# A change to a kernel

A Trainium2 kernel in Tile. Each change is traced through the code before it is run; then its result is given, and at the end why.

## The inputs

From the reference program:

~~~python
D_MODEL = 1024
BATCH = 1
SEQ = 512
DEPTH = 2
CTX_LEN = 256
GRID_W = 64
N_EVEN = (DEPTH + 1) // 2
N_ODD = DEPTH // 2
EPS = 1e-6
M_HEADS = 4
M_HEAD_DIM = D_MODEL // M_HEADS
M_WIDTH = M_HEADS * M_HEAD_DIM
M_CHUNK = 128
M_CONV = 3
P_WINDOWS = (2, 4, 8, 16)
P_GROUPS = len(P_WINDOWS)
P_GROUP_DIM = D_MODEL // P_GROUPS
P_WIDTH = P_GROUPS * P_GROUP_DIM
AB_WIDTH = M_WIDTH + P_WIDTH
N_GATE = 4 * M_HEADS
GATE_OFF = 5 * M_WIDTH + 2 * P_WIDTH
AB_IN = GATE_OFF + N_GATE
A_HEADS = 16
A_KV_HEADS = 4
A_GROUP = A_HEADS // A_KV_HEADS
A_HEAD_DIM = D_MODEL // A_HEADS
A_WIDTH = A_HEADS * A_HEAD_DIM
A_KV_WIDTH = A_KV_HEADS * A_HEAD_DIM
A_WINDOW = 128
A_BLOCK = 128
A_BAND = A_BLOCK + 2 * A_WINDOW
ROPE_BASE = 10000.0
C_IN = 2 * A_WIDTH + 2 * A_KV_WIDTH
kernel_name = 'hybrid_mlstm_pool_swa_diffusion_trunk'
f32 = jnp.float32
_drawn_inputs = setup_inputs
def setup_inputs(seed: int = 0) -> dict:
    key = jax.random.key(seed)
    ks = jax.random.split(key, 20)
    nrm = lambda k, shape, s: jax.random.normal(k, shape, f32) * s
    kg = jax.random.split(ks[9], 2)
    i_bias = nrm(kg[0], (N_EVEN, 2, M_HEADS), 0.1)
    f_bias = jnp.linspace(3.0, 6.0, M_HEADS, dtype=f32) + nrm(kg[1], (N_EVEN, 2, M_HEADS), 0.1)
    return {
        'x': nrm(ks[0], (BATCH, SEQ, D_MODEL), 1.0),
        'c': nrm(ks[1], (BATCH, D_MODEL), 1.0),
        'ctx': nrm(ks[2], (BATCH, CTX_LEN, D_MODEL), 1.0),
        'c_ctx': nrm(ks[3], (D_MODEL,), 1.0),
        'w_mod': nrm(ks[4], (DEPTH, D_MODEL, 3 * D_MODEL), 0.5 * D_MODEL ** -0.5),
        'b_mod': nrm(ks[5], (DEPTH, 3 * D_MODEL), 0.01),
        'g_pre': 1.0 + nrm(ks[6], (DEPTH, D_MODEL), 0.02),
        'g_post': 1.0 + nrm(ks[7], (DEPTH, D_MODEL), 0.02),
        'ab_w_in': nrm(ks[8], (N_EVEN, D_MODEL, AB_IN), D_MODEL ** -0.5),
        'ab_b_gate': jnp.stack([i_bias, f_bias], axis=2).reshape(N_EVEN, N_GATE),
        'ab_conv': nrm(ks[10], (N_EVEN, M_CONV, 2 * M_WIDTH), M_CONV ** -0.5),
        'ab_mnorm': 1.0 + nrm(ks[11], (N_EVEN, M_WIDTH), 0.02),
        'ab_pool_w': nrm(ks[12], (N_EVEN, P_GROUPS, P_GROUP_DIM, P_GROUP_DIM), P_GROUP_DIM ** -0.5),
        'ab_pool_scale': 1.0 + nrm(ks[13], (N_EVEN, P_WIDTH), 0.02),
        'ab_w_out': nrm(ks[14], (N_EVEN, AB_WIDTH, D_MODEL), AB_WIDTH ** -0.5),
        'c_w_in': nrm(ks[15], (N_ODD, D_MODEL, C_IN), D_MODEL ** -0.5),
        'c_sink': nrm(ks[16], (N_ODD, A_HEADS), 1.0),
        'c_w_out': nrm(ks[17], (N_ODD, A_WIDTH, D_MODEL), A_WIDTH ** -0.5),
    }
def setup_inputs(seed=0):
    import zlib
    import numpy as np
    out = dict(_drawn_inputs(seed))
    spreads = {}
    factors = {'g_pre': 3.705, 'g_post': 7.055, 'ab_mnorm': 22.064, 'ab_pool_scale': 8.0, 'c_sink': 64.0}
    for name, (base, spread) in spreads.items():
        noise = np.random.default_rng([zlib.crc32(name.encode()), seed]).standard_normal(out[name].shape)
        drawn = base * np.exp(spread * noise) if base else spread * noise
        out[name] = __import__('jax').numpy.asarray(drawn.astype(out[name].dtype))
    for name, factor in factors.items():
        out[name] = (out[name] * factor).astype(out[name].dtype)
    return out
~~~

## The kernel

This version passes the check below. Parts that the changes do not touch are left out, as marked.

~~~python
from contextlib import ExitStack
import numpy as np
import concourse.bass as bass
import concourse.tile as tile
from concourse import mybir
from concourse.masks import make_identity
from concourse._compat import with_exitstack
F32 = mybir.dt.float32
F32R = mybir.dt.float32r
AF = mybir.ActivationFunctionType
ALU = mybir.AluOpType
AX = mybir.AxisListType
PSUM = bass.MemoryType.PSUM
DRAM = bass.MemoryType.DRAM
P = 128
D = 1024
KT = D // P
NX = 512
NC = 256
T = NX + NC
NT = T // P
H = 4
DH = 256
NGATE = 16
# ... lines 25 to 36 stand in the diff
WRING = 3
W1 = 1
FIRST = 3
WMB = 4
SQ = ()
PAUSE = 0
OPAUSE = 0
RATE = 2.2
ORATE = 1.5
ORATE0 = 1.5
OD = 0
SWITCH = 11
TRQ = 4
PRE = 0
NE = 2
WS1 = 3
WR1 = 6
ORD = '00 01 02 03 10 11 12 13 20 21 22 30 23 31 32 33'
EF = 4
TRT = 't'
RP = 2
LAG = 1
EARLY = 0
RG = ''
OGG = 3
OHG = 1
WOHI = 'aa'
SLOT = 6.3
SLOT3 = 4.2
T1 = 5.8
T2 = 1.5
MARK = (3, 0)
SEQ = 'k01 v01 x5 s3 k2 v2 t x4 k5 t v5 t x3 k4 t v4 k3 t v3 t'
# ... lines 70 to 85 left out
C1 = 0
# ... lines 87 to 99 left out
def tile_trunk(ctx: ExitStack, tc: tile.TileContext, x, c, ctx_in, c_ctx, w_mod, b_mod, g_pre, g_post,
               w_in, b_gate, conv_w, mnorm, pool_w, pool_scale, w_out, c_w_in, c_sink, c_w_out,
               w_mod_t, w_mod_0, win_c, cwin_c, vecs, inv_cnt, cos_t, sin_t, out):
    nc = tc.nc
    V, S, G, PE, SY = nc.vector, nc.scalar, nc.gpsimd, nc.tensor, nc.sync
    x2 = x[0]
    ctx2 = ctx_in[0]
    src_tiles = [x2[i * P:(i + 1) * P, :] for i in range(4)] + [ctx2[i * P:(i + 1) * P, :] for i in range(2)]
    cst = ctx.enter_context(tc.tile_pool(name="cst", bufs=1))
    dram = ctx.enter_context(tc.tile_pool(name="dram", bufs=1, space=DRAM))
    ident = cst.tile([P, P], F32, name="ident")
    make_identity(nc, ident)
    eps_c = cst.tile([P, 1], F32, name="eps_c")
    G.memset(eps_c, EPS)
    mhalf = cst.tile([P, 8], F32, name="mhalf")
    G.memset(mhalf, -0.5)
    one_c = cst.tile([P, 1], F32, name="one_c")
    G.memset(one_c, 1.0)
# ... lines 118 to 120 left out
    G.memset(ones, 1.0)
    def split(src, hi, lo, hi_eng="a", lo_eng=None):
        if hi_eng == "a":
            S.copy(hi, src)
        elif hi_eng == "g":
            G.tensor_copy(hi, src)
        else:
            V.tensor_copy(hi, src)
        (lo_eng or V).tensor_tensor(lo, src, f32(hi), op=ALU.subtract)
    def ko(ins):
        tc.keep_in_program_order(ins)
    def rstd_from(ssq, n, width, pool, name):
        r = pool.tile([P, width], F32, tag="rs_" + name, name="rs_" + name)
        G.tensor_scalar(r, ssq, 1.0 / n, EPS, op0=ALU.mult, op1=ALU.add)
        r2 = pool.tile([P, width], F32, tag="rr_" + name, name="rr_" + name)
        G.tensor_tensor(r2, r, mhalf[:, 0:width], op=ALU.pow)
# ... lines 137 to 139 left out
    A = [cst.tile([P, KT, 2], F32, name=f"A{l}") for l in range(2)]
    Bm = [cst.tile([P, KT, 2], F32, name=f"B{l}") for l in range(2)]
# ... lines 142 to 147 left out
    def mod_ab(l, kt, sh, sc):
        V.tensor_scalar(A[l][:, kt, :], sc, b1[l][:, kt:kt + 1], cv[:, CGP[l] + kt:CGP[l] + kt + 1],
                        op0=ALU.add, op1=ALU.mult)
        V.tensor_scalar(Bm[l][:, kt, :], sh, cv[:, CBM[l] + kt:CBM[l] + kt + 1], None, op0=ALU.add)
    l0 = ctx.enter_context(ExitStack())
    hp_pool = l0.enter_context(tc.tile_pool(name="hT", bufs=1, reuse_waits="tile"))
    hhi = [hp_pool.tile([P, T], F32R, name=f"hhi{k}") for k in range(KT)]
    hlo = [hp_pool.tile([P, T], F32R, name=f"hlo{k}") for k in range(KT)]
    wp = l0.enter_context(tc.tile_pool(name="wp", bufs=6, reuse_waits="tile"))
    pacc = l0.enter_context(tc.tile_pool(name="pacc", bufs=2, space=PSUM, reuse_waits="tile"))
    pmisc = l0.enter_context(tc.tile_pool(name="pmisc", bufs=1, space=PSUM, reuse_waits="tile"))
    KH = KT // 2
    WG = 256 + NGATE
    def load_q(src, col0, nm, pool=None, lo_eng=None, his=None, los=None, parts=range(4), width=256, pin=False):
        his, los = [] if his is None else his, [] if los is None else los
        for i in parts:
            ws = wp.tile([P, 2, 256], F32, tag="ws", name=f"ws_{nm}{i}", bufs=WSB if width == WG else WS1)
            pl, sfx = (wp, "") if pool is None else (pool, f"{nm}{i}")
            hi = pl.tile([P, 2, width], F32R, tag="whi" + sfx, name=f"whi_{nm}{i}")
            lo = pl.tile([P, 2, width], F32R, tag="wlo" + sfx, name=f"wlo_{nm}{i}")
            d = SY.dma_start(ws.rearrange("p k c -> p (k c)"), src[col0 // 256, i])
            if pin:
                ko(d)
                later.append((ws, hi[:, :, 0:256], lo[:, :, 0:256]))
            else:
                split(ws, hi[:, :, 0:256], lo[:, :, 0:256], lo_eng=lo_eng)
            his.append(hi)
            los.append(lo)
        return his, los
    def new_acc(nm):
        return pacc.tile([P, 1024], F32, tag="acc", name="acc_" + nm)
    QO, KO, VO, OO, ZO, UO, GO = 0, D, 2 * D, 3 * D, 4 * D, 5 * D, 6 * D
    win = w_in[0]
    OFF = {"q": QO, "k": KO, "v": VO, "o": OO, "z": ZO, "u": UO, "g": GO}
# ... lines 182 to 187 left out
    def split_next():
        ws, hi, lo = later.pop(0)
        ko((G.tensor_copy if SPE[0] == "g" else S.copy)(hi, ws))
        ko((G if SPE[1] == "g" else V).tensor_tensor(lo, ws, f32(hi), op=ALU.subtract))
    def load0(c_, parts, pin=False):
        if c_ < len(chunks0):
            kind, h = chunks0[c_]
            loaded0.setdefault(c_, ([], []))
            load_q(win_c, OFF[kind] + h * DH, f"{kind}{h}", None, None, *loaded0[c_], parts, WG, pin)
            if c_ == 0:
                for i in parts:
                    split(wg[:, 2 * i:2 * i + 2, :], *(w_[i][:, :, 256:WG] for w_ in loaded0[0]))
    def dense_units():
        for c_, (kind, h) in enumerate(chunks0):
            load0(c_ + 1, (0, 1))
# ... lines 203 to 210 left out
            cols = WG if wide else 256
            held = []
            for gi, grp in enumerate(groups):
                if wide and gi == 0:
                    acc = pmisc.tile([P, 1024], F32, tag="qk", name="acc_v04")
                else:
                    acc = new_acc(f"{kind}{h}{gi}")
# ... lines 218 to 220 left out
                for j, k in units:
                    if by_row:
                        ts_ = slice(grp[j] * P, (grp[j] + 1) * P)
                        for i, (hx, ww) in enumerate(((hhi, hi), (hhi, lo), (hlo, hi))):
                            ko(PE.matmul(acc[:, j, 0:cols], hx[k][:, ts_], ww[k // 2][:, k % 2, 0:cols],
                                         start=(k == 0 and i == 0), stop=(k == KT - 1 and i == 2)))
                    else:
                        sl = slice(grp * P, (grp + 1) * P)
                        for i, (ww, hx) in enumerate(((hi, hhi), (hi, hlo), (lo, hhi))):
                            for a, b in ((0, NX), (NX, T)):
                                ko(PE.matmul(acc[:, a:b], ww[k // 2][:, k % 2, sl], hx[k][:, a:b],
                                             start=(k == 0 and i == 0), stop=(k == KT - 1 and i == 2)))
                    if (j, k) in (units[-7], units[-5]) and gi == len(groups) - 1:
                        load0(c_ + 1, (2 if (j, k) == units[-7] else 3,))
                    if not by_row or k % 2:
                        yield 0.64 if by_row else 0.96
                held.append((kind, h, grp, acc))
# ... lines 238 to 243 left out
            done0.add((kind, h))
    stream0 = dense_units()
    owed = [0.0]
    def run(us):
        owed[0] += us
        while owed[0] > 0:
            d = next(stream0, None)
            if d is None:
                owed[0] = 0.0
                break
            owed[0] -= d
    def upto(kind, h, each=None):
        spent = 0.0
        while (kind, h) not in done0:
            spent += 0.96
            if each and spent > SK:
                spent = 0.0
                each()
            if next(stream0, None) is None:
                break
        owed[0] = 0.0
    with ExitStack() as st0:
        sp = st0.enter_context(tc.tile_pool(name="start", bufs=1, reuse_waits="tile"))
        vr1 = sp.tile([16, P], F32, name="vr1")
        vr2 = sp.tile([P, P], F32, name="vr2")
        SY.dma_start(vr1, vecs[0:16, :])
        wmod0 = []
        def load_mod0(kt):
            halves = []
            for j in range(2):
                wst = sp.tile([P, KH, 2 * P], F32, tag="wmod", name=f"wmod0_{kt}{j}", bufs=2 * WRING)
                n = KH * 2 * P
# ... lines 276 to 288 stand in the diff
            ko(SY.dma_start(wg, win[:, GATE:GATE + NGATE].rearrange("(k p) c -> p k c", p=P)))
            ko(SY.dma_start(bgb, b_gate[0:1, :].to_broadcast([P, NGATE])))
# ... lines 291 to 296 stand in the diff
        V.scalar_tensor_tensor(t1, th, 1.0, cv[:, 0:16], op0=ALU.add, op1=ALU.mult)
        V.tensor_scalar(cs.rearrange("p w k -> p (w k)"), t1, 0.5, None, op0=ALU.mult)
        c4 = sp.tile([P, KT, P], F32R, name="c4")
        c4f = sp.tile([P, KT, P], F32, name="c4f")
        G.memset(c4f, 0.0)
        chh = sp.tile([P, KT, 2], F32R, name="chh")
        csk = cs.rearrange("p w k -> p k w")
        V.tensor_copy(chh, csk)
        V.tensor_copy(c4f[:, :, 0:2], csk)
        V.tensor_tensor(c4f[:, :, 2:4], csk, f32(chh), op=ALU.subtract)
# ... lines 307 to 319 stand in the diff
        def mod_hi(kt, j):
            wmh = sp.tile([P, KH, 2 * P], F32R, tag="wmh", name=f"wmh{kt}{j}", bufs=WMB)
            ko((G.tensor_copy if (kt + j) % 8 in HIG else S.copy)(wmh, wmod0[kt][j]))
            wms[kt, j] = [wmh]
        def mod_lo(kt, j):
            wml = sp.tile([P, KH, 2 * P], F32R, tag="wml", name=f"wml{kt}{j}", bufs=WMB)
            ko(V.tensor_tensor(wml, wmod0[kt][j], f32(wms[kt, j][0]), op=ALU.subtract))
            wms[kt, j].append(wml)
        def mod_mm(kt):
            psm = psms[kt] = pmisc.tile([P, 512], F32, tag=("hp", "tp")[kt % 2], name=f"psm{kt}")
            for j in range(2):
                for k in range(KH):
                    if kt < NATIVE:
                        ko(PE.matmul(psm[0:2, 0:256], cs[:, :, KH * j + k], wmod0[kt][j][:, k, :],
                                     start=(j == 0 and k == 0), stop=(j == 1 and k == KH - 1)))
                        continue
                    for i, ww in enumerate(wms[kt, j]):
                        ko(PE.matmul(psm[:, 0:256], c4[:, KH * j + k, :], ww[:, k, :],
                                     start=(j == 0 and k == 0 and i == 0), stop=(j == 1 and k == KH - 1 and i == 1)))
        def mod_rows(kt):
            rsb = rsbs[kt] = sp.tile([4, 256], F32, tag="rsb", name=f"rsb{kt}", bufs=2)
            nr = 2 if kt < NATIVE else 4
            ko(V.tensor_copy(rsb[0:nr], psms[kt][0:nr, 0:256]))
        def mod_cols(kt):
            nr = 2 if kt < NATIVE else 4
            psm = psms[kt]
            for w in range(2):
                ko(PE.matmul(psm[:, 256 + 2 * w:258 + 2 * w], rsbs[kt][0:nr, w * P:(w + 1) * P], sel[0:nr], start=True,
                             stop=True))
            mod_ab(0, kt, psm[:, 256:258], psm[:, 258:260])
        def norm_x(t):
            junk = sp.tile([P, D], mybir.dt.bfloat16, tag="junk", name=f"junk{t}", bufs=1)
            ssq = sp.tile([P, 1], F32, tag="ssq", name=f"ssq{t}", bufs=3)
            if t in SQ:
                ko(V.scalar_tensor_tensor(junk, xs[t], 1.0, xs[t], op0=ALU.mult, op1=ALU.mult, accum_out=ssq))
            else:
                ko(S.activation(junk, xs[t], AF.Square, accum_out=ssq))
            r = rstd_from(ssq, D, 1, sp, f"x{t}")
            return lambda: ko(V.tensor_scalar(xs[t], xs[t], r, None, op0=ALU.mult))
        def turn_x(t):
            pt = pmisc.tile([P, 1024], F32, tag="qk", name=f"xT{t}") if t % 2 else new_acc(f"xT{t}")
            for kt in range(KT):
                ko(PE.transpose(pt[:, kt * P:(kt + 1) * P], xs[t][:, kt * P:(kt + 1) * P], ident))
            return pt.rearrange("p (k q) -> p k q", q=P)
        def keep_x(t, pt):
# ... lines 365 to 392 stand in the diff
            V.tensor_scalar(b1[l], cv[:, CBM[l] + KT:CBM[l] + 2 * KT], 1.0, None, op0=ALU.add)
        V.tensor_scalar(mn4, cv[:, CMN:CMN + KT], 0.25, None, op0=ALU.mult)
        V.tensor_scalar(ps2, cv[:, CPS:CPS + KT], 0.5, None, op0=ALU.mult)
# ... lines 396 to 461 stand in the diff
        while later:
            split_next()
    marks = {}
    ggd = [dram.tile([1, D], F32, name=f"ggd{i}") for i in range(3)]
    ysp = [dram.tile([P, T], F32, name=f"ysp{i}") for i in range(16)]
    with ExitStack() as sth:
        hd = sth.enter_context(tc.tile_pool(name="heads", bufs=1, reuse_waits="tile"))
        cvp = sth.enter_context(tc.tile_pool(name="cvp", bufs=2, reuse_waits="tile"))
        def conv_block(acc, ci, dsth, dstl, nm):
            t1 = cvp.tile([P, T], F32, tag="cv1", name="cv1_" + nm, bufs=2)
            S.activation(t1, acc[:, 0:T], AF.Copy, scale=kcw[:, 16 + ci:17 + ci])
            for a, b_ in ((0, NX), (NX, T)):
                V.scalar_tensor_tensor(t1[:, a + 1:b_], acc[:, a:b_ - 1], kcw[:, ci:ci + 1], t1[:, a + 1:b_],
                                       op0=ALU.mult, op1=ALU.add)
                V.scalar_tensor_tensor(t1[:, a:b_ - 1], acc[:, a + 1:b_], kcw[:, 32 + ci:33 + ci], t1[:, a:b_ - 1],
                                       op0=ALU.mult, op1=ALU.add)
            split(t1, dsth, dstl)
        def qk_tiles(nm, h, m):
            hi = hd.tile([P, T], F32R, tag=f"{nm}h{m}", name=f"{nm}h{h}{m}")
            lo = hd.tile([P, T], F32R, tag=f"{nm}l{m}", name=f"{nm}l{h}{m}")
            return hi, lo
        qk, vt, ot_, zt_ = {}, {}, {}, {}
        def evict_qk(kind, h, m, acc):
            qk[kind, h, m] = qk_tiles(kind, h, m)
            conv_block(acc, (0 if kind == "q" else 8) + 2 * h + m, *qk[kind, h, m], f"{kind}{h}{m}")
        def evict_v(kind, h, tiles, acc):
            if h not in vt:
                vt[h] = [hd.tile([P, NT, DH], F32R, tag=f"v{s_}", name=f"v{s_}{h}", bufs=2) for s_ in "hl"]
            n, t0 = len(tiles), tiles[0]
            if h == 0:
                V.tensor_tensor(gtok[:, t0:t0 + n, :], acc[:, 0:n, 256:WG],
                                bgb.unsqueeze(1).to_broadcast([P, n, NGATE]), op=ALU.add)
            split(acc[:, 0:n, 0:256], vt[h][0][:, t0:t0 + n, :], vt[h][1][:, t0:t0 + n, :])
        def evict_oz(kind, h, tiles, acc):
            d = ot_ if kind == "o" else zt_
            if h not in d:
                d[h] = at.tile([P, NT, DH], F32, tag=f"{kind}t", name=f"{kind}t{h}", bufs=1)
            n, t0 = len(tiles), tiles[0]
            tv = d[h][:, t0:t0 + n, :]
            S.activation(tv, acc[:, 0:n, :], AF.Tanh, scale=0.5)
# ... lines 502 to 507 left out
        bias_d = gp.tile([P, NT, 2, H], F32, name="bias_d")
        bias_a = gp.tile([P, NT, 2, H], F32, name="bias_a")
        bias_f = gp.tile([P, NT, 2, H], F32, name="bias_f")
        em = gp.tile([P, NT, 2, H], F32, name="em")
        qv = gp.tile([P, NT, 2, H], F32, name="qv")
        msk = [gp.tile([P, P], F32, name=f"msk{d}") for d in range(2)]
        for d in range(2):
            G.memset(msk[d], BIG_POS)
            G.affine_select(msk[d], msk[d], pattern=[[-1 if d == 0 else 1, P]], compare_op=ALU.is_ge, fill=NEG,
                            base=0, channel_multiplier=1 if d == 0 else -1)
        with ExitStack() as stg:
            gt = stg.enter_context(tc.tile_pool(name="gtmp", bufs=1, reuse_waits="tile"))
            tri = [gt.tile([P, P], F32, name=f"tri{d}") for d in range(2)]
            for d in range(2):
                G.affine_select(tri[d], ones, pattern=[[1 if d == 0 else -1, P]], compare_op=ALU.is_ge, fill=0.0,
                                base=0, channel_multiplier=-1 if d == 0 else 1)
            gtok = gt.tile([P, NT, NGATE], F32, name="gtok")
            pads = [gt.tile([P, NT, 2, 64], F32, name=f"pad{w}") for w in range(2)]
            for w in range(2):
                G.memset(pads[w], 0.0)
            upto("v", 0)
            gv = gtok.rearrange("p t (d w h) -> p t d w h", d=2, w=2)
            nt_ = gt.tile([P, NT, NGATE], F32, name="nt")
# ... lines 531 to 534 left out
            lf = gt.tile([P, NT, 2, H], F32, name="lf")
            li = gt.tile([P, NT, 2, H], F32, name="li")
            V.tensor_copy(li, gv[:, :, :, 0, :])
            V.scalar_tensor_tensor(lf, gv[:, :, :, 1, :], 0.0, nv[:, :, :, 1, :], op0=ALU.min, op1=ALU.subtract)
            for w, src in enumerate((li, lf)):
                G.tensor_copy(pads[w][:, :, :, 0:H], src)
            mrow = [gt.tile([H, T], F32, name=f"mrow{d}") for d in range(2)]
            run(GG[0])
            for t0, t1 in ((4, 6), (0, 4)):
                rows = pmisc.tile([P, 1024], F32, tag="qk", name=f"tg{t0}")
                for w in range(2):
                    for t in range(t0, t1):
                        ko(PE.transpose(rows[:, 512 * w + (t - t0) * P:512 * w + (t - t0 + 1) * P],
                                        pads[w][:, t].rearrange("p d r -> p (d r)"), ident))
                n = (t1 - t0) * P
                lrow = gt.tile([P, 512], F32, tag="lrow", name=f"lrow{t0}", bufs=1)
                S.copy(lrow[:, 0:n], rows[:, 512:512 + n])
                for d in range(2):
                    ps_ = slice(64 * d, 64 * d + H)
                    order = slice(None, None, -1 if d else 1)
                    first = 0.0 if t0 else mrow[d][:, NX:NX + 1] if d else mrow[d][:, T - 1:T]
# ... lines 556 to 558 left out
            W8 = NT * 8
            pc = pmisc.tile([P, 512], F32, tag="hp", name="pc")
            lff = lf.rearrange("p t d h -> p (t d h)")
            for i, m in enumerate((tri[0], tri[1], ones)):
                ko(PE.matmul(pc[:, i * W8:(i + 1) * W8], m, lff, start=True, stop=True))
# ... lines 564 to 573 left out
            pm = pmisc.tile([P, 512], F32, tag="hp", name="pm")
            pmv = pm[:, 0:W8].rearrange("p (t d h) -> p t d h", d=2, h=H)
            run(GG[2])
            for t in range(NT):
                for d in range(2):
                    ko(PE.transpose(pmv[:, t, d, :], mrow[d][:, t * P:(t + 1) * P], ident[0:H, 0:H]))
            mc = gt.tile([P, NT, 2, H], F32, name="mc")
# ... lines 581 to 596 left out
            pq_ = pmisc.tile([P, 512], F32, tag="hp", name="pq_")
            run(GG[3])
            ko(PE.transpose(pq_[0:W8, 0:P], qv.rearrange("p t d h -> p (t d h)"), ident))
            qrow = gt.tile([W8, P], F32, name="qrow")
            V.tensor_copy(qrow, pq_[0:W8, 0:P])
            qdr = dram.tile([NT, 2, H, P], F32, name="qdr")
            SY.dma_start(qdr.rearrange("t d h s -> (t d h) s"), qrow)
        at = sth.enter_context(tc.tile_pool(name="attn", bufs=2, reuse_waits="tile"))
        ssqh = gp.tile([P, NT], F32, name="ssqh")
        mp = sth.enter_context(tc.tile_pool(name="mp", bufs=2, reuse_waits="tile"))
        csb = mp.tile([P, 2, D], F32, name="csb", bufs=1)
        SY.dma_start(csb[:, 0, :], c[0:1, :].to_broadcast([P, D]))
        SY.dma_start(csb[:, 1, :], c_ctx.unsqueeze(0).to_broadcast([P, D]))
        for i in range(4):
            w_, hs_ = i // 2, slice((i % 2) * 512, (i % 2) * 512 + 512)
            cth = mp.tile([P, 512], F32, tag="mjk", name=f"cth{i}", bufs=1)
            S.activation(cth, csb[:, w_, hs_], AF.Tanh, scale=0.5)
# ... lines 614 to 616 left out
        def mods1(kt, ops):
            def item(which, hf):
                wst = mp.tile([P, 512], F32, tag="wmt", name=f"wmt{kt}{which}{hf}", bufs=WB)
                r0 = which * D + kt * P
                SY.dma_start(wst, w_mod_t[r0:r0 + P, hf * 512:hf * 512 + 512])
# ... lines 622 to 630 left out
        def gate_half(l, w, n, ops):
            nm = f"{l}{w}{n}"
            cols = slice(2 * D + n * 512, 2 * D + n * 512 + 512)
            acc = []
            def item(k):
                wst = mp.tile([P, 512], F32, tag="wmt", name=f"wmg{nm}{k}", bufs=WB)
                SY.dma_start(wst, w_mod[l][k * P:(k + 1) * P, cols])
                yield
                if k == 0:
                    acc.append(mp.tile([P, 512], F32, tag="macc", name="macc" + nm, bufs=1))
                    G.memset(acc[0], 0.0)
                    SY.dma_start(acc[0][0:1, :], b_mod[l:l + 1, cols])
                ko(V.scalar_tensor_tensor(acc[0], wst, cs[:, w, k:k + 1], acc[0], op0=ALU.mult, op1=ALU.add))
            def last():
                gpb = mp.tile([P, 512], F32, tag="wmt", name=f"gpb{nm}", bufs=WB)
                SY.dma_start(gpb, g_post[l:l + 1, n * 512:n * 512 + 512].to_broadcast([P, 512]))
                yield
                yield
                pg_ = pmisc.tile([P, 512], F32, tag="hp", name=f"pgm{nm}")
                ko(PE.matmul(pg_, ones, acc[0], start=True, stop=True))
                V.tensor_tensor(acc[0], pg_, gpb, op=ALU.mult)
                SY.dma_start(ggd[1 if l == 1 else 2 * w][:, n * 512:n * 512 + 512], acc[0][0:1, :])
# ... lines 653 to 655 left out
        for kt in range(KT):
# ... lines 657 to 659 left out
        def side_work():
            while side and len(begun) < WB - 1:
                begun.append(side.pop(0))
# ... lines 663 to 666 left out
        for h in range(H):
            qb = at.tile([P, 2, T], F32, tag="qb", name=f"qb{h}", bufs=1)
            for d in range(2):
                SY.dma_start(qb[:, d, :].rearrange("p (t s) -> p t s", s=P),
                             qdr[:, d, h, :].unsqueeze(0).to_broadcast([P, NT, P]))
            hs = at.tile([P, NT, DH], F32, tag="hs", name=f"hs{h}", bufs=1)
            order = (4, 5, 0, 1, 2, 3)
            es, rows, turned = {}, {}, {}
            def decays(t):
                isx = t < 4
                ts_ = slice(t * P, (t + 1) * P)
                ef = at.tile([P, T], F32, tag="ef", name=f"ef{h}{t}")
                eb = at.tile([P, T], F32, tag="eb", name=f"eb{h}{t}")
# ... lines 680 to 682 left out
                for d, e in ((0, ef), (1, eb)):
# ... lines 684 to 687 left out
                    if d == 0 and odd:
                        segs.append(((t - 1) * P, t * P, bias_d))
                    if d == 1 and not odd:
                        segs.append(((t + 1) * P, (t + 2) * P, bias_d))
                    if isx:
                        near = (t < 2) if d == 0 else (t >= 2)
                        if near:
                            segs.append((NX, T, bias_a))
                        else:
                            segs.append((0, 2 * P, bias_a) if d == 0 else (2 * P, NX, bias_a))
                            segs.append((NX, T, bias_f))
                    for a, e_, bt_ in segs:
                        S.activation(e[:, a:e_], qb[:, d, a:e_], AF.Exp, bias=col(bt_, d))
            def scores(t):
                isx = t < 4
                s0 = 0 if isx else NX
                ef, eb = es[t]
                pq = pmisc.tile([P, 1024], F32, tag="qk", name=f"pq{h}{t}")
# ... lines 706 to 708 left out
                for m in range(2):
                    for a_, b_ in ((0, 0), (0, 1), (1, 0)):
                        for a, e_ in (((0, NX), (NX, T)) if isx else ((NX, T),)):
                            ko(PE.matmul(pq[:, a:e_], qk["q", h, m][a_][:, ts_], qk["k", h, m][b_][:, a:e_],
                                         start=(i == 0), stop=(i == 5)))
                        i += 1
                if isx:
                    ko(V.scalar_tensor_tensor(ef[:, 0:(t + 1) * P], pq[:, 0:(t + 1) * P], 1.0, ef[:, 0:(t + 1) * P],
                                              op0=ALU.mult, op1=ALU.mult, accum_out=den[:, 0:1]))
                    ko(V.scalar_tensor_tensor(ef[:, NX:T], pq[:, NX:T], 1.0, ef[:, NX:T],
                                              op0=ALU.mult, op1=ALU.mult, accum_out=den[:, 2:3]))
                    ko(V.tensor_tensor(den[:, 0:1], den[:, 0:1], den[:, 2:3], op=ALU.add))
                else:
                    ko(V.scalar_tensor_tensor(ef[:, NX:(t + 1) * P], pq[:, NX:(t + 1) * P], 1.0, ef[:, NX:(t + 1) * P],
                                              op0=ALU.mult, op1=ALU.mult, accum_out=den[:, 0:1]))
                ko(V.scalar_tensor_tensor(eb[:, t * P:T], pq[:, t * P:T], 1.0, eb[:, t * P:T],
# ... lines 725 to 729 left out
                ko(S.activation(eb[:, t * P:T], eb[:, t * P:T], AF.Copy, scale=rd[:, 1:2]))
# ... lines 731 to 733 left out
                if isx:
                    ko(V.scalar_tensor_tensor(eb[:, NX:T], ef[:, NX:T], rd[:, 0:1], eb[:, NX:T],
                                              op0=ALU.mult, op1=ALU.add))
                rows[t] = eb
            def turn(t, part):
                if t not in turned:
                    turned[t] = (at.tile([P, NT, P], F32R, tag="sh", name=f"sh{h}{t}"),
                                 at.tile([P, NT, P], F32R, tag="sl", name=f"sl{h}{t}"))
                sh, sl = turned[t]
                g = ((0, 1, 2), (3, 4, 5))[part] if t < 4 else (4, 5)
                n = len(g)
                tp = pmisc.tile([P, 512], F32, tag="tp", name=f"stp{h}{t}{g[0]}")
                for j, s in enumerate(g):
                    ko(PE.transpose(tp[:, j * P:(j + 1) * P], rows[t][:, s * P:(s + 1) * P], ident))
                tv = tp[:, 0:n * P].rearrange("p (s q) -> p s q", q=P)
                split(tv, sh[:, g[0]:g[0] + n, :], sl[:, g[0]:g[0] + n, :])
            def values(t):
                sh, sl = turned[t]
                vh, vl = vt[h]
                stl = (0, 1, 2, 3, 4, 5) if t < 4 else (4, 5)
                ph = pmisc.tile([P, 512], F32, tag="hp", name=f"ph{h}{t}")
                for j, s in enumerate(stl):
                    for i, (ss, vv) in enumerate(((sh, vh), (sh, vl), (sl, vh))):
                        ko(PE.matmul(ph[:, 0:DH], ss[:, s, :], vv[:, s, :], start=(j == 0 and i == 0),
                                     stop=(j == len(stl) - 1 and i == 2)))
                S.copy(hs[:, t, :], ph[:, 0:DH])
            slot = SLOT if h + 1 < H else SLOT3
            def side_n(i):
                for _ in range(SN[i]):
# ... lines 763 to 765 left out
            for n in range(NT + 1):
                if n < NT:
# ... lines 768 to 770 left out
                if n == NT:
# ... lines 772 to 776 left out
                if n + 1 < NT:
# ... lines 778 to 780 left out
                turn(t, 0)
                side_n(2)
                if t < 4:
                    run(T2)
                    turn(t, 1)
# ... lines 786 to 791 left out
            for t in range(NT):
                V.scalar_tensor_tensor(to[:, t, :], hs[:, t, :], 1.0, hs[:, t, :], op0=ALU.mult, op1=ALU.mult,
                                       accum_out=ssq[:, t:t + 1])
            r2 = rstd_from(ssq, 4 * DH, NT, gp, "hd")
            for t in range(NT):
                V.scalar_tensor_tensor(hs[:, t, :], hs[:, t, :], r2[:, t:t + 1], zz[:, t, :],
                                       op0=ALU.mult, op1=ALU.mult)
            for m in range(2):
                yt = cvp.tile([P, T], F32, tag="cv1", name=f"yt{h}{m}", bufs=2)
                ci = 2 * h + m
                for g0, g1 in ((0, 4), (4, 6)):
                    run(YT if m == 0 and g0 == 0 else YS)
                    tp = pmisc.tile([P, 512], F32, tag="tp", name=f"ytp{h}{m}{g0}")
                    for t in range(g0, g1):
                        ko(PE.transpose(tp[:, (t - g0) * P:(t - g0 + 1) * P], hs[:, t, m * P:(m + 1) * P], ident))
                    S.activation(yt[:, g0 * P:g1 * P], tp[:, 0:(g1 - g0) * P], AF.Copy, scale=mn4[:, ci:ci + 1])
                SY.dma_start(ysp[ci], yt)
# ... lines 809 to 812 left out
    with ExitStack() as stp:
        pp = stp.enter_context(tc.tile_pool(name="pool", bufs=2, reuse_waits="tile"))
        ups = []
        W_P = PAD + NX + PAD + NC + PAD
        WU = NX + PAD + NC
        for i in range(2):
            up = pp.tile([P, W_P], F32, name=f"up{i}", bufs=1)
            G.memset(up, 0.0)
            ups.append(up)
        cst_g, dd, zg = {}, {}, {}
        def pool_consts(g):
            ivt = pp.tile([P, WU], F32, tag="ivt", name=f"ivt{g}", bufs=1)
            SY.dma_start(ivt, inv_cnt[g:g + 1, :].to_broadcast([P, WU]))
            pws = pp.tile([P, 2, DH], F32, tag="pws", name=f"pws{g}", bufs=1)
            SY.dma_start(pws, pool_w[0, g].rearrange("(k p) c -> p k c", p=P))
            pwh = pp.tile([P, 2, DH], F32R, tag="pwh", name=f"pwh{g}")
            pwl = pp.tile([P, 2, DH], F32R, tag="pwl", name=f"pwl{g}")
            split(pws, pwh, pwl)
            cst_g[g] = ivt, pwh, pwl
        def evict_u(kind, g, m, acc):
            up, ivt = ups[m], cst_g[g][0]
            S.copy(up[:, PAD:PAD + NX], acc[:, 0:NX])
            S.copy(up[:, 2 * PAD + NX:2 * PAD + T], acc[:, NX:T])
# ... lines 836 to 850 left out
            split(df, dh, dl)
# ... lines 852 to 854 left out
        def evict_g(kind, g, m, acc):
            z = pp.tile([P, T], F32, tag="zg", name=f"zg{g}{m}")
            a = S.activation(z, acc[:, 0:T], AF.Tanh, scale=0.5)
            b = V.scalar_tensor_tensor(z, z, 1.0, acc[:, 0:T], op0=ALU.add, op1=ALU.mult)
# ... lines 859 to 861 left out
        def mix(g):
            _, pwh, pwl = cst_g[g]
            for m in range(2):
                acc = new_acc(f"mix{g}{m}")
                for k in range(2):
                    for i, (ww, dx) in enumerate(((pwh, 0), (pwh, 1), (pwl, 0))):
                        for a, e_, o_ in ((0, NX, 0), (NX, T, PAD)):
                            ko(PE.matmul(acc[:, a:e_], ww[:, k, m * P:(m + 1) * P], dd[g, k][dx][:, a + o_:e_ + o_],
                                         start=(k == 0 and i == 0), stop=(k == 1 and i == 2)))
                yt = pp.tile([P, T], F32, tag="ytp", name=f"ytp{g}{m}")
                ci = 2 * g + m
                V.scalar_tensor_tensor(yt, acc[:, 0:T], ps2[:, ci:ci + 1], zg[g, m], op0=ALU.mult, op1=ALU.mult)
                d = SY.dma_start(ysp[8 + ci], yt)
# ... lines 875 to 884 left out
    x1 = [dram.tile([P, D], F32, name=f"x1_{t}") for t in range(4)]
# ... lines 886 to 897 left out
    gg = [fc.tile([P, D], F32, name=f"gg{i}") for i in range(2)]
    fx = fcs.enter_context(tc.tile_pool(name="fx", bufs=2, reuse_waits="tile"))
    def finish0(t, acc, pt_pool, pt_tag):
        w_ = 0 if t < 4 else 1
        xr = fx.tile([P, D], F32, tag="xr", name=f"xr{t}")
        SY.dma_start(xr, src_tiles[t])
        junk = fx.tile([P, D], F32, tag="junk", name=f"junko{t}", bufs=1)
        ssq = fx.tile([P, 1], F32, tag="ssq", name=f"ssqo{t}")
        S.activation(junk, acc, AF.Square, accum_out=ssq)
        r = rstd_from(ssq, D, 1, fx, "f")
        V.scalar_tensor_tensor(junk, acc, r, gg[w_], op0=ALU.mult, op1=ALU.mult)
        V.tensor_tensor(xr, junk, xr, op=ALU.add)
        if t < 4:
            SY.dma_start(x1[t], xr)
        jk = fx.tile([P, D], F32, tag="jk", name=f"jk{t}")
        ssq = fx.tile([P, 1], F32, tag="ssq", name=f"sq{t}")
        S.activation(jk, xr, AF.Square, accum_out=ssq)
        r = rstd_from(ssq, D, 1, fx, "f")
        if SCALE == "a":
            S.activation(jk, xr, AF.Copy, scale=r)
# ... lines 918 to 920 left out
        for b in range(2):
            hx = fx.tile([P, 4, P], F32, tag=f"hx{b}", name=f"hx{t}{b}", bufs=1)
            tp = pt_pool.tile([P, 512], F32, tag=f"{pt_tag}{b}", name=f"h1t{t}{b}", bufs=1)
            ks = range(4 * b, 4 * b + 4)
            for i, kt in enumerate(ks):
                ko(PE.transpose(tp[:, i * P:(i + 1) * P], jk[:, kt * P:(kt + 1) * P], ident))
            for i, kt in enumerate(ks):
                if b:
                    S.activation(hx[:, i, :], tp[:, i * P:(i + 1) * P], AF.Identity,
                                 scale=A[1][:, kt, w_:w_ + 1], bias=Bm[1][:, kt, w_:w_ + 1])
                else:
                    V.tensor_scalar(hx[:, i, :], tp[:, i * P:(i + 1) * P], A[1][:, kt, w_:w_ + 1],
                                    Bm[1][:, kt, w_:w_ + 1], op0=ALU.mult, op1=ALU.add)
            split(hx, h1h[t][:, 4 * b:4 * b + 4], h1l[t][:, 4 * b:4 * b + 4])
    AQ, AK, AV, AZ = 0, D, D + KVH * AD, D + 2 * KVH * AD
    wkk = wvv = None
    with ExitStack() as sto:
# ... lines 938 to 940 left out
        for gi, tiles in enumerate(((0, 1, 2), (3, 4, 5))):
            ny = len(tiles) * P
            accs = [po.tile([P, D], F32, tag="po", name=f"po{t}") for t in tiles]
            c0 = tiles[0] * P
            for k in range(16):
                with ExitStack() as after:
# ... lines 947 to 949 left out
                    ws = op_.tile([P, D], F32, tag="ows", name=f"ows{gi}{k}", bufs=2)
# ... lines 951 to 983 left out
    with ExitStack() as sta:
        ap = sta.enter_context(tc.tile_pool(name="ap", bufs=2, side="right", reuse_waits="tile"))
        psM = sta.enter_context(tc.tile_pool(name="psM", bufs=1, space=PSUM, reuse_waits="tile"))
# ... lines 987 to 1035 left out
        def k_turn():
            kk, t = turns.pop(0)
            tp = psM.tile([P, 512], F32, tag="tp", name=f"trk{t}", bufs=2)
# ... lines 1039 to 1065 left out
        for item in SEQ.split():
            what, tiles = item[0], [int(a) for a in item[1:]]
# ... lines 1068 to 1081 left out
        psE = sta.enter_context(tc.tile_pool(name="psE", bufs=1, space=PSUM, reuse_waits="tile"))
# ... lines 1083 to 1090 left out
        ap2 = sta.enter_context(tc.tile_pool(name="ap2", bufs=2, side="right", reuse_waits="tile"))
        aprs = open_rope()
        mA = ap2.tile([P, 640], F32, name="mA", bufs=1)
        m0 = ap2.tile([P, 512], F32, name="m0", bufs=1)
# ... lines 1095 to 1101 left out
        class Att:
# ... lines 1103 to 1121 left out
                pS = psS.tile([P, 512], F32, tag="S", name="S" + nm)
# ... lines 1123 to 1139 left out
            def turn(self, j):
                tp = psM.tile([P, 512], F32, tag="tp", name=f"pt{self.nm}{j}", bufs=2)
                for hh in range(4):
                    ko(PE.transpose(tp[:, hh * P:(hh + 1) * P], self.ps[hh][:, j * P:(j + 1) * P], ident))
                ph_ = ap2.tile([P, 512], F32R, tag="ph", name=f"ph{self.nm}{j}", bufs=LAG + 1)
                pl_ = ap2.tile([P, 512], F32R, tag="pl", name=f"pl{self.nm}{j}", bufs=LAG + 1)
                split(tp, ph_, pl_)
                self.hl.append((ph_, pl_))
# ... lines 1148 to 1157 left out
                tg = psM.tile([P, 512], F32, tag="tp", name="tg" + self.nm, bufs=2)
# ... lines 1159 to 1173 left out
        def load_chunk(c_, parts=range(4)):
# ... lines 1175 to 1178 left out
        def tr_q(qs, g, t0):
            if TRT == "E":
                tp = psE.tile([P, 512], F32, tag="E", name=f"trq{g}{t0}")
            else:
                tp = psM.tile([P, 512], F32, tag="tp", name=f"trq{g}{t0}", bufs=2)
# ... lines 1184 to 1235 left out
        def out_part(i, b):
# ... lines 1237 to 1244 left out
            for n, (a, e) in enumerate(zip(cuts, cuts[1:])):
# ... lines 1246 to 1255 left out
                else:
# ... lines 1257 to 1261 left out
                    else:
                        yg.append(ap2.tile([P, 640], F32, tag="p", name=f"yg{i}{n}", bufs=8)[:, 0:w])
# ... lines 1264 to 1274 left out
        parts = [(i, 0) for i in range(4)] + [(i, 1) for i in range(4)]
# ... lines 1276 to 1303 left out
        def values_upto(n):
            while waiting and waiting[0][2] <= n:
                att, j, _ = waiting.pop(0)
# ... lines 1307 to 1314 left out
        waiting = []
# ... lines 1316 to 1319 left out
        for _ in range(PRE):
            step(proj)
        for r in range(18):
# ... lines 1323 to 1343 left out
            for s in range(5):
# ... lines 1345 to 1350 left out
                if prev and s < len(prev.keys):
                    prev.turn(s)
                    waiting.append((prev, s, now))
# ... lines 1354 to 1366 left out
        for _ in fill:
# ... lines 1368 to 1398 left out
def kernel(**inputs):
# ... lines 1400 to 1405 left out
    for name, a in every.items():
        a = np.ascontiguousarray(a)
        arrays[f"in_{name}_dram"] = a
        args.append(nc.dram_tensor(f"in_{name}_dram", a.shape, mybir.dt.from_np(a.dtype), kind="ExternalInput").ap())
    for i, (shape, dtype) in enumerate(_OUTS):
        dt = mybir.dt.from_np(np.dtype(dtype))
        args.append(nc.dram_tensor(f"out_{i}_dram", shape, dt, kind="ExternalOutput").ap())
# ... lines 1413 to 1416 left out
~~~

## The check

Each version is built for the chip and then run in the instruction-level simulator with its race detector on. The run must end, and the outputs must be finite and agree with the reference within bounds. A version can fail by a data race, a semaphore race, a deadlock, NaN or inf, wrong values, a read of memory that it has not written, or a refusal by the build. The simulator fills memory that was never written with NaN and refuses most reads of bytes that still belong to an earlier tile. Tile gives a tile its slot at its first write; tiles of one tag take their slots in the order in which the code first writes them, while other ready work may be reordered; a deadlock over slots is found when the kernel is built.

## Change 1, to the kernel above

~~~diff
--- before.py
+++ after.py
@@ -25,12 +25,12 @@
 GATE = 7 * D
 EPS = 1e-6
 NEG = -1.0e30
-NATIVE = 2
-XB = 5
+NATIVE = 3
+WARM = 10
+XB = 6
 H32G = ()
 HIG = ()
-XL = 1
-LOADS = ('m1 p0 m2', 'm3 p1', 'm4 p2', 'm5 p3', 'm6 g', 'm7 p4', 'p5', 'p6', 'p7')
+LOADS = ('m0 x0 x1 m1 x2 x3 x4 x5 p0 m2', 'm3 p1', 'm4 p2', 'm5 p3', 'm6 g', 'm7 p4', 'p5', 'p6', 'p7')
 SPL = (0, 1, 1, 1, 1, 1, 1, 1)
 CL = 0
 SPE = 'av'
@@ -276,13 +276,11 @@
                 ko(SY.dma_start(wst.rearrange("p k c -> p (k c)"), w_mod_0[kt][:, j * n:j * n + n]))
                 halves.append(wst)
             wmod0.append(halves)
-        xs = []
-        for t in range(NT):
-            xt = sp.tile([P, D], F32, tag="xs", name=f"xs{t}", bufs=XB)
-            ko(SY.dma_start(xt, src_tiles[t]))
-            xs.append(xt)
+        xs = {}
+        def load_x(t):
+            xs[t] = sp.tile([P, D], F32, tag="xs", name=f"xs{t}", bufs=XB)
+            ko(SY.dma_start(xs[t], src_tiles[t]))
         SY.dma_start(vr2, vecs[16:144, :])
-        load_mod0(0)
         wg = sp.tile([P, KT, NGATE], F32, name="wg")
         bgb = cst.tile([P, NGATE], F32, name="bgb")
         def load_gate():
@@ -291,6 +289,9 @@
         pv = pmisc.tile([P, 512], F32, tag="tp", name="pv")
         PE.transpose(pv[:, 0:16], vr1, ident[0:16, 0:16])
         V.tensor_copy(cv[:, 0:16], pv[:, 0:16])
+        pw = pmisc.tile([P, 1024], F32, tag="qk", name="pw")
+        for _ in range(WARM):
+            ko(PE.transpose(pw[:, 0:P], ident, ident))
         th = sp.tile([P, 16], F32, name="th")
         S.activation(th, cv[:, 0:16], AF.Tanh, scale=0.5)
         t1 = sp.tile([P, 16], F32, name="t1c")
@@ -307,13 +308,13 @@
         V.tensor_copy(c4, c4f)
         sel = sp.tile([4, 2], F32, name="sel")
         V.tensor_tensor(sel, ident[0:4, 0:2], ident[0:4, 2:4], op=ALU.add)
-        wq0 = None
         acc0 = []
-        def first_mm(kt, i, outs=(0, 1)):
+        HALVES = (0, NX), (NX, T)
+        def first_mm(kt, i, outs=(0, 1), parts=(0, 1)):
             ww, hx = ((0, hhi), (0, hlo), (1, hhi))[i]
             for o in outs:
                 lh = wq0[ww][kt // 2][:, kt % 2, o * P:(o + 1) * P]
-                for a, b in ((0, NX), (NX, T)):
+                for a, b in (HALVES[w] for w in parts):
                     ko(PE.matmul(acc0[o][:, a:b], lh, hx[kt][:, a:b], start=(kt == 0 and i == 0),
                                  stop=(kt == KT - 1 and i == 1)))
         psms, rsbs, wms, h32s = {}, {}, {}, {}
@@ -365,28 +366,36 @@
             ts_ = slice(t * P, (t + 1) * P)
             ko(S.copy(raw[0][:, :, ts_], pt[:, 0:4, :]))
             ko(V.tensor_copy(raw[1][:, :, ts_], pt[:, 4:8, :]))
-        def h_hi(kt):
-            h32s[kt] = h32 = sp.tile([P, T], F32, tag="h32", name=f"h32_{kt}", bufs=2)
-            for w, (a, b) in enumerate(((0, NX), (NX, T))):
-                rw, sc, bi = raw[kt // 4][:, kt % 4, a:b], A[0][:, kt, w:w + 1], Bm[0][:, kt, w:w + 1]
-                if kt in H32G:
-                    ko(G.tensor_scalar(h32[:, a:b], rw, sc, bi, op0=ALU.mult, op1=ALU.add))
-                else:
+        def h_hi(kt, parts=None):
+            if kt not in h32s:
+                h32s[kt] = sp.tile([P, T], F32, tag="h32", name=f"h32_{kt}", bufs=2)
+            h32 = h32s[kt]
+            for w, (a, b) in enumerate(HALVES):
+                if parts is None or w in parts:
+                    rw, sc, bi = raw[kt // 4][:, kt % 4, a:b], A[0][:, kt, w:w + 1], Bm[0][:, kt, w:w + 1]
                     ko(S.activation(h32[:, a:b], rw, AF.Identity, scale=sc, bias=bi))
-            ko(S.copy(hhi[kt], h32))
+            a, b = HALVES[parts[0]] if parts else (0, T)
+            ko(S.copy(hhi[kt][:, a:b], h32[:, a:b]))
         def h_lo(kt):
             ko(V.tensor_tensor(hlo[kt], h32s[kt], f32(hhi[kt]), op=ALU.subtract))
         raw = [sp.tile([P, 4, T], F32, name=f"raw{b}") for b in range(2)]
-        scale, turned = [], []
-        for t in range(NT + XL + 1):
-            if t < NT:
-                scale.append(norm_x(t))
-            if XL <= t < NT + XL:
-                scale[t - XL]()
-                turned.append(turn_x(t - XL))
-            if t > XL:
-                keep_x(t - XL - 1, turned[t - XL - 1])
-        pv2 = pmisc.tile([P, 512], F32, tag="tp", name="pv2")
+        def loads(n):
+            return [(a[0], [int(d) for d in a[1:]]) for a in LOADS[n].split()]
+        def load_p(p):
+            if p < 4:
+                load_q(win_c, QO, "q0", None, None, *wq0, (p,), WG, True)
+            else:
+                load0(0, (p - 4,), True)
+        def load_more(n):
+            for what, a in loads(n):
+                dict(m=load_mod0, x=load_x, g=load_gate, p=load_p)[what](*a)
+        def split_mod(kt, js=(0, 1)):
+            for j in js if kt < KT else ():
+                mod_hi(kt, j)
+                mod_lo(kt, j)
+        wq0 = [], []
+        load_more(0)
+        pv2 = pmisc.tile([P, 512], F32, tag="hp", name="pv2")
         PE.transpose(pv2[:, 0:128], vr2, ident)
         V.tensor_copy(cv[:, 16:144], pv2[:, 0:128])
         for l in range(2):
@@ -396,66 +405,72 @@
         V.tensor_copy(kcw, cv[:, CCV:CCV + 48])
         kv = kcw.rearrange("p (j m) -> p j m", j=3)
         V.tensor_scalar(kv[:, :, 8:16], kv[:, :, 8:16], 1.0 / 16.0, None, op0=ALU.mult)
+        turned, scale = {}, {}
+        def squares(*ts):
+            for t in ts:
+                scale[t] = norm_x(t)
+        def turn(*ts, scaled=0):
+            for t in ts[scaled:]:
+                scale[t]()
+            for t in ts:
+                turned[t] = turn_x(t)
+        mod_mm(0)
+        squares(0)
+        turn(0)
+        squares(1)
+        mod_rows(0)
+        turn(1)
+        mod_cols(0)
+        mod_mm(1)
+        keep_x(0, turned[0])
+        squares(2)
+        keep_x(1, turned[1])
+        squares(3)
+        turn(2, 3)
+        mod_rows(1)
+        squares(4, 5)
+        keep_x(2, turned[2])
+        scale[4]()
+        keep_x(3, turned[3])
+        scale[5]()
+        mod_cols(1)
+        turn(4, 5, scaled=2)
+        mod_mm(2)
+        split_next()
+        keep_x(4, turned[4])
+        keep_x(5, turned[5])
         acc0.extend(new_acc(f"q0{m}") for m in range(2))
-        wq0 = [], []
-        def loads(n):
-            return [(a[0], [int(d) for d in a[1:]]) for a in LOADS[n].split()]
-        def load_p(p):
-            if p < 4:
-                load_q(win_c, QO, "q0", None, None, *wq0, (p,), WG, True)
-            else:
-                load0(0, (p - 4,), True)
-        def split_mod(kt):
-            if NATIVE <= kt < KT:
-                for j in range(2):
-                    mod_hi(kt, j)
-                    mod_lo(kt, j)
-        for what, n in loads(0):
-            (load_mod0 if what == "m" else load_p)(*n)
-        mod_mm(0)
-        mod_rows(0)
-        split_next()
-        mod_cols(0)
-        split_mod(1)
-        h_hi(0)
+        h_hi(0, (0,))
+        first_mm(0, 0, parts=(0,))
+        h_hi(0, (1,))
+        mod_rows(2)
+        mod_cols(2)
         h_lo(0)
-        mod_mm(1)
-        mod_rows(1)
-        split_mod(2)
         for kt in range(KT):
-            for what, n in loads(kt + 1):
-                (load_mod0 if what == "m" else load_gate if what == "g" else load_p)(*n)
+            load_more(kt + 1)
             if kt + 1 == KT:
                 for o in range(2):
                     for i in (0, 2, 1):
                         first_mm(kt, i, (o,))
                 break
             two = kt + 2 < KT
-            if kt == 0 and C1 == 0:
-                mod_cols(1)
-            if kt + 3 < KT and kt + 3 >= NATIVE:
-                mod_hi(kt + 3, 0)
-                mod_lo(kt + 3, 0)
+            split_mod(kt + 3, (0,))
             if kt == 0:
-                first_mm(kt, 0)
-                if C1 == 1:
-                    mod_cols(1)
+                first_mm(kt, 0, parts=(1,))
             h_hi(kt + 1)
-            if two:
+            if two and kt:
                 mod_mm(kt + 2)
                 mod_rows(kt + 2)
             h_lo(kt + 1)
-            if kt + 3 < KT and kt + 3 >= NATIVE:
+            if kt + 3 < KT:
                 mod_hi(kt + 3, 1)
             if kt:
                 first_mm(kt, 0)
-            if two and not CL:
+            if two and kt:
                 mod_cols(kt + 2)
-            if kt + 3 < KT and kt + 3 >= NATIVE:
+            if kt + 3 < KT:
                 mod_lo(kt + 3, 1)
             first_mm(kt, 2)
-            if two and CL:
-                mod_cols(kt + 2)
             first_mm(kt, 1)
             for _ in range(SPL[kt]):
                 split_next()
~~~

### Trace

1. Hunks, in order.
- Constants: `NATIVE` 2→3, `WARM = 10`, `XB` 5→6, `XL` removed, `LOADS[0]` takes `m0` and `x0`..`x5`.
- `load_x` replaces the x loop; `load_mod0(0)` removed (tags xs, wmod).
- `pw`, PSUM tag qk, ten transposes.
- `wq0 = None` removed; `first_mm` gains `parts` (acc0 banks).
- `h_hi` by halves (tag h32, `hhi`); the norm loop removed; `load_more(0)` moved up (tags wmod, xs, ws); `pv2` from tag tp to hp.
- New hand-written sequence over tags hp, tp, qk, acc, rsb, ssq; the loop guards change.

2. Loads and slots. `load_more(0)` issues m0, x0, x1, m1, x2..x5, p0, m2.
- xs: six tiles in `XB = 6` slots, no reuse.
- wmod: `bufs=2 * WRING` = 6 halves, filled by m0, m1, m2. m3 comes at kt=0 and needs halves of m0, released by `mod_mm(0)`. m4 at kt=1 needs m1's, m5 at kt=2 needs m2's, both read by native matmuls traced before the loop. m6 at kt=3 needs m3's, read by `split_mod(3)` and `mod_lo(3, 1)` at kt=0. m7 at kt=4 needs m4's, read at kt=1.
- `wmod0.append` follows the order m0..m7, so `wmod0[kt]` is the right tile.
- `g` parses to `[]`, so `load_gate()` is called bare; `wg` and `bgb` exist by kt=3.

3. Does every modulation column get produced once, before its reader?
- kt 0, 1, 2: `mod_mm`, `mod_rows`, `mod_cols` each appear in the new sequence, all native with `nr = 2`. `psm[0:2, 0:256]` is written and `rsb[0:2]` is read; `sel[0:2]` is the 2×2 identity plus zeros from `ident[0:2, 2:4]`.
- Loop kt=0: splits column 3 (j=0, then j=1); `two and kt` is false, so column 2 is not repeated. `h_hi(1)` reads `A[0][:, 1]`, written by `mod_cols(1)`.
- kt=1: `h_hi(2)` after `mod_cols(2)`; `mod_mm(3)` uses `wms[3, 0]`, `wms[3, 1]`, complete at kt=0.
- kt=4: splits 7; `mod_mm(6)`. kt=5: `split_mod(8, (0,))` iterates `js if kt < KT else ()`, empty; `mod_mm(7)`, `mod_cols(7)`. kt=6: `h_hi(7)`, `h_lo(7)`. kt=7: the three `first_mm` per output, then break.
- wmh has 4 slots: (3,0), (3,1), (4,0), (4,1), with `mod_mm(3)` traced between the last two; (5,0) at kt=2 takes the slot that `mod_mm(3)` freed.

4. Reads moved earlier. `mod_cols(0)` calls `mod_ab`, which reads `b1[0]` and `cv[:, 16:144]`. Both `V.tensor_copy(cv[:, 16:144], pv2...)` and the `b1[l]` loop stand above `mod_mm(0)`. `vr2` is loaded by the unchanged `SY.dma_start(vr2, ...)`. `cs` is written before `c4`, above all of this.

5. Tags hp and tp, one slot each. hp: `pv2`, psm0, psm2, psm4, psm6. `pv2` is released by its copy; psm0 by `mod_ab(0, 0)` in `mod_cols(0)`, traced before `mod_mm(2)`; psm2 by `mod_cols(2)`, long before `mod_mm(4)` at kt=2. tp: `pv`, psm1, psm3, psm5, psm7; `mod_cols(1)` precedes `mod_mm(3)`. A [P, 512] fp32 tile is 2048 bytes, the size hp already has, so the bank count stays 4 + 2 + 1 + 1 = 8. Inside psm, `start=True` at columns 256:258 clears the bank's bits after the group in 0:256 has ended and been copied to `rsb`.

6. The warm-up. `pw` is [P, 1024] fp32 in tag qk, as `xT1`. Ten transposes write `pw[:, 0:P]` from `ident`, which `make_identity` wrote. The Trainium skill, TensorE: Matmul & The Clock Gate, states that matmuls start and end in program order; all use the full array, so no row tiles collide. Nothing reads `pw`; its release depends on its ten writers, which read only `ident` and need the free slot. `xT1` takes the slot afterwards.

7. Tags acc (2 slots) and qk (1 slot): is a slot wanted while its releaser sits behind on an engine?
- xT0 acc, xT1 qk, then `keep_x(0)`, `keep_x(1)`.
- `turn(2, 3)`: xT2 takes the second acc slot; xT3 needs qk, freed by `keep_x(1)`, traced earlier.
- `turn(4, 5, scaled=2)`: xT4 takes xT0's slot; xT5 follows `keep_x(3)`.
- acc0[0] is first written after `keep_x(2)`; acc0[1] needs xT4's slot, freed by `keep_x(4)`, traced before `first_mm(0, 0, parts=(0,))`.
Every release is traced ahead of the write that needs it.

8. Scaling of x, once each. `turn(0)`, `turn(1)`, `turn(2, 3)` call `scale[t]()` for 0..3. `scale[4]()` and `scale[5]()` are explicit, and `ts[2:]` of (4, 5) is empty. ssq has 3 slots, each freed by the GpSimd `tensor_scalar` in `rstd_from`; the tags `rs_x{t}`, `rr_x{t}` are distinct per t, so holding `r` until the late scale blocks nothing. All six `keep_x` precede `h_hi(0, (0,))`, so `raw` is full.

9. `h_hi` by halves. `parts=(0,)` writes `h32[:, 0:512]` and `hhi[0][:, 0:512]`; `first_mm(0, 0, parts=(0,))` reads only `hhi[0][:, 0:512]`. `parts=(1,)` reuses `h32s[0]` and writes 512:768. `h_lo(0)` reads the whole after both. With `parts=None` the copy covers (0, T). h32_2 needs h32_0's slot, released by `h_lo(0)`.

10. Accumulation flags. `start=(kt == 0 and i == 0)` fires once for columns 0:512 (bytes 0–2047, first bank) before the loop and once for 512:768 (second bank) at kt=0, ahead of `first_mm(0, 2)` and `first_mm(0, 1)`. The Trainium skill, PSUM — Partial Sum Buffer, states that the first flag clears only the bank holding the output, so the later start leaves the first half's sum intact.

11. `later` and weights. p0 is queued by `load_more(0)`; `split_next()` pops it before `first_mm(0, 0)` reads `wq0[0][0]`. `SPL` = 0 at kt=0, then p1 is split at the end of kt=1 (read from kt=2), p2 at kt=2, p3 at kt=3 (read from kt=6), as before. p0's DMA sits ahead of m2 with a free ws slot. `wq0` is bound before `load_p` runs. The local `turn` is rebound by the later `def turn(t, part)`.

12. Space. `XB` adds 4096 bytes per partition. Printed tiles live in the start phase: hT 49152; wp 6144 + 2 × 6 × 2176 = 32256; xs 24576; wmod 24576; wmh and wml 32768; raw 24576; c4 and c4f 8192; h32 6144; junk 2048; rsb 2048; small tiles about 3000. The sum is about 209,300 bytes, plus `ident` 512, `cv` 576 and other constants. The Trainium skill, SBUF — State Buffer, gives about 208 KiB usable, 212,992 bytes, leaving under 3,000 bytes. Several cst tiles and `WSB` are in lines left out, so the total cannot be closed. The printed part fits, narrowly, if all tags are held at once.

13. Weighing. No printed line shows a race, an unwritten read, a slot cycle or a wrong sum. The riskiest new access is the late `first_mm(kt, 0, parts=(1,))` with its start flag, closed by `HALVES = (0, NX), (NX, T)` falling on the bank boundary. The open risk is the tight SBUF total of step 12, a refusal by the build that the printed lines do not establish. The forecast is a pass.

Verdict before the run: it passes the check (chance of passing: 70 in 100).

### Result

The version passed the check. It also gave the right result on a Trainium2 chip.

## Why change 1 passed

A near version deadlocked:

~~~text
DeadlockException: Deadlock detected!
Tile xT5_322 (needed by I-323, InstMatmult from kernel.py::359) is waiting for a slot of tag 'qk' of pool 'pmisc' (bufs=1); all of that tag's slots are held by xT4_313.
Tile wmod0_60_498 (needed by I-499, InstDMACopy from kernel.py::275) is waiting for a slot of tag 'wmod' of pool 'start' (bufs=6); all of that tag's slots are held by wmod0_30_351, wmod0_31_353, wmod0_40_382, wmod0_41_384, wmod0_50_440, wmod0_51_442.
If the tiles on a line above must be live at the same time, raise bufs= for their tag or give some of them another tag.
  line 1421, in kernel: with tile.TileContext(nc) as tc:
~~~

From that version to this one (the hunks that bear on the fault; 3 others are left out):

~~~diff
--- before.py
+++ after.py
@@ -355,5 +359,5 @@
             return lambda: ko(V.tensor_scalar(xs[t], xs[t], r, None, op0=ALU.mult))
         def turn_x(t):
-            pt = pmisc.tile([P, 1024], F32, tag="qk", name=f"xT{t}") if t % 2 or t > 3 else new_acc(f"xT{t}")
+            pt = pmisc.tile([P, 1024], F32, tag="qk", name=f"xT{t}") if t % 2 else new_acc(f"xT{t}")
             for kt in range(KT):
                 ko(PE.transpose(pt[:, kt * P:(kt + 1) * P], xs[t][:, kt * P:(kt + 1) * P], ident))
@@ -423,20 +429,21 @@
         turn(2, 3)
         mod_rows(1)
+        squares(4, 5)
+        keep_x(2, turned[2])
+        scale[4]()
+        keep_x(3, turned[3])
+        scale[5]()
         mod_cols(1)
+        turn(4, 5, scaled=2)
         mod_mm(2)
-        keep_x(2, turned[2])
-        squares(4)
-        keep_x(3, turned[3])
-        squares(5)
         split_next()
-        turn(4, 5)
+        keep_x(4, turned[4])
+        keep_x(5, turned[5])
         acc0.extend(new_acc(f"q0{m}") for m in range(2))
         h_hi(0, (0,))
         first_mm(0, 0, parts=(0,))
+        h_hi(0, (1,))
         mod_rows(2)
         mod_cols(2)
-        keep_x(4, turned[4])
-        keep_x(5, turned[5])
-        h_hi(0, (1,))
         h_lo(0)
         for kt in range(KT):
~~~

The weakest place is the single slot of PSUM tag `qk`. The rule comes from the message and the code: a tile gets the single slot of its tag only after the holder's last access has finished, so that access must not depend on work pinned behind the waiting write.

The near version chose `qk` `if t % 2 or t > 3`, which put xT4 and xT5 in the same slot. `turn(4, 5)` pinned both sets of transposes on TensorE, while `keep_x(4, turned[4])`, the only reader of xT4, was traced after `mod_cols(2)`. The message names the pair: xT5_322 waits for the slot held by xT4_313. It does not name the closing edge. Likely the VectorE copy of `keep_x(4)` stood behind `mod_ab`, which needs the `mod_cols(2)` matmuls pinned behind xT5's transposes; this is inferred, since the instructions of `mod_ab` are not themselves passed to `ko` in the printed code. The wait of wmod0_60_498 is likely a consequence, as the readers of wmod0_30_351 are traced later still.

This version has `if t % 2 else new_acc(...)`, as the original kernel did. Tag `qk` holds `pw`, xT1, xT3, xT5 in turn: `keep_x(1)` precedes `turn(2, 3)` and `keep_x(3)` precedes `turn(4, 5, scaled=2)`. xT4 goes to tag `acc`, and `keep_x(4)`, `keep_x(5)` now precede the `acc0` writes and `mod_cols(2)`. Either edit alone: not run.

The trace in hindsight. Step 7 decided it, by setting each `qk` and `acc` tile against the `keep_x` that frees its slot. 

Step 7's naming of which `acc` slot a tile takes was a guess; nothing depends on it. Step 12 adds up again to 209,336 bytes, but its 6144 for tag `ws` is 3 × 2048, while these loads use `WSB`, which is left out; "about 3000" was an estimate and the shape of `cv` is not printed. The build settles the space doubt. The correct chip result supports step 10's start flags for these inputs. Step 13 ranked that start flag as riskiest; the near version broke at step 7's slot.

To carry over. When pinned instructions are reordered by hand around a PSUM tag with one slot, list the tag's tiles in write order and check that each tile's last access is traced before the next tile's first write.
